# A change to a kernel

A Trainium2 kernel in raw Bass. Each change is traced through the code before it is run; then its result is given, and at the end why.

## The inputs

From the reference program:

~~~python
D_MODEL = 1024
BATCH = 1
SEQ = 512
DEPTH = 1
CHUNK = 64
N_MEM = 256
EPS = 1e-6
ROPE_THETA = 10000.0
NEG = -1e30
A_HEADS = 4
A_DK = 64
A_DV = 2 * A_DK
A_QK_W = A_HEADS * 2 * A_DK
A_WIDTH = A_HEADS * A_DV
Q_BLOCK = 128
B_HEADS = 8
B_DH = 64
B_WIDTH = B_HEADS * B_DH
B_LEFT_CHUNKS = 8
B_MAX_REL = 256
X_HEADS = 4
X_DH = D_MODEL // X_HEADS
D_FF = -(-(8 * D_MODEL) // (3 * 256)) * 256
OFF_QA = 0
OFF_KA = OFF_QA + A_QK_W
OFF_VA = OFF_KA + A_QK_W
OFF_QB = OFF_VA + A_WIDTH
OFF_KB = OFF_QB + B_WIDTH
OFF_VB = OFF_KB + B_WIDTH
OFF_GA = OFF_VB + B_WIDTH
OFF_GB = OFF_GA + D_MODEL
IN_COLS = OFF_GB + D_MODEL
GRID_W = 64
CTX_LEN = 256
D_HYENA = 512
D_GLA = D_MODEL - D_HYENA
GLA_HEADS = 4
GLA_DK = D_GLA // 2
GLA_DV = D_GLA
GLA_HEAD_DK = GLA_DK // GLA_HEADS
GLA_HEAD_DV = GLA_DV // GLA_HEADS
GATE_RANK = 16
GATE_NORMALIZER = 16.0
GLA_CHUNK = 64
SHORT_CONV = 3
FILTER_EMB = 33
FILTER_BANDS = (FILTER_EMB - 1) // 2
FILTER_HIDDEN = 64
FAST_DECAY_PCT = 0.3
def setup_inputs(seed=0):
    out = dict(first_inputs(seed))
    for name, value in second_inputs(seed + 1).items():
        if name != "x":
            out[name + "_2"] = value
    return out
def setup_inputs(seed=0):
    import zlib
    import numpy as np
    out = dict(_drawn_inputs(seed))
    spreads = {}
    factors = {'lam_k1': 3.595,
     'lam_q2': 3.807,
     'rel_bias': 8.0,
     'norm_cross_g': 8.0,
     'norm_mem_g': 6.595,
     'ctx_2': 3.68,
     'c_ctx_2': 4.791,
     'conv_b_2': 3.777,
     'gk_b_fwd_2': 8.0,
     'gk_w_bwd_2': 3.787,
     'gk_b_bwd_2': 8.0,
     'gla_norm_2': 8.0,
     'norm_ffn_g': 5.65,
     'norm_mlp_2': 3.799}
    for name, (base, spread) in spreads.items():
        noise = np.random.default_rng([zlib.crc32(name.encode()), seed]).standard_normal(out[name].shape)
        drawn = base * np.exp(spread * noise) if base else spread * noise
        out[name] = __import__('jax').numpy.asarray(drawn.astype(out[name].dtype))
    for name, factor in factors.items():
        out[name] = (out[name] * factor).astype(out[name].dtype)
    return out
~~~

## The kernel

This version passes the check below. Parts that the changes do not touch are left out, as marked.

~~~python
import collections
from contextlib import ExitStack
import concourse.bass as bass
import numpy as np
from concourse import mybir
ALU = mybir.AluOpType
ACT = mybir.ActivationFunctionType
AX = mybir.AxisListType
F32 = mybir.dt.float32
F32R = mybir.dt.float32r
P = 128
D = 1024
DT = D // P
S = 512
# ... lines 15 to 30 left out
HT = D_HY // P
# ... lines 32 to 43 left out
WEAVE = [("hyp", i) for i in HYP_FIRST] + [("us", i) for i in range(4)] + [("hyp", i) for i in HYP_LAST]
PAIRS = 2
UU_BANK = {0: 5, 4: 6, 2: 3, 6: 4, 1: 2, 5: 0, 3: 7, 7: 1}
UNFOLD = (("hyp", 6, 0, 2, 8, 0), ("hyp", 10, 1, 3, 2, 1), ("hyp", 7, 6, 4, 3, 4), ("hyp", 11, 7, 5, 6, 5))
COS_AT, SIN_AT = (0, 1, 8, 2), (4, 5, 3, 6)
# ... lines 49 to 67 left out
class Stage:
    def __init__(self, name, n, kt, source, ring=(0, 1, 2), wide=False, gives=None):
        self.name, self.n, self.kt, self.source, self.ring = name, n, kt, source, ring
        self.wide = wide
        self.gives = gives or (lambda i: True)
# ... lines 73 to 77 left out
class Own:
    def __init__(self, eng, sem):
        self.eng, self.sem, self.n = eng, sem, 0
    def mark(self, ins):
        ins.then_inc(self.sem, 1)
        self.n += 1
    def settle(self):
        self.eng.wait_ge(self.sem, self.n)
    def step(self, ins):
        self.mark(ins)
        self.settle()
def build(nc, t, out):
    ctx = ExitStack()
    with ctx:
        top = [16896]
        def place(name, shape, dt=F32, at=None):
            size = int(np.prod(shape[1:])) * 4
            if at is None:
# ... lines 96 to 113 left out
        tmp = [place(f"tmp{i}", [P, S]) for i in range(4)]
# ... lines 115 to 233 left out
        us = [[z(f"us{p}{i}", kb, [P, S]) for i, kb in enumerate(places)]
# ... lines 235 to 243 left out
        ps = ctx.enter_context(nc.psum_tensor("ps", [P, 8, S], F32))
        def bank(i, n=S, m=P):
# ... lines 246 to 266 left out
        w_m1, w_m2 = t["w_mlp1_2"][0], t["w_mlp2_2"][0]
        gates_slab = w_in2.rearrange("(k p) n -> p k n", p=P)[:, :, N_IN_2 - 2 * RANK:N_IN_2]
        stages = [
            Stage("ra", 4, DT, row_pairs(w_in, 0), (0, 1, 2, 5), True),
            Stage("rb", 4, DT, columns(w_in, c0=4), (6, 0, 1, 2)),
            Stage("va", 4, DT, row_pairs(w_in, 8 * P), (3, 4, 7, 5), True),
            Stage("vb", 4, DT, row_pairs(w_in, 20 * P), (0, 1, 2, 6), True),
            Stage("qkb", 8, DT, columns(w_in, c0=12), (0, 1)),
            Stage("gate", 16, DT, columns(w_in, c0=24), (0, 1)),
            Stage("up", 16, 4, pairs(up_a, up_b)),
            Stage("out", 8, DT, columns(t["w_out"][0]), (1, 2, 0)),
            Stage("mk", 8, DT, columns(w_ckv)),
            Stage("mv", 8, DT, row_pairs(w_ckv, 8 * P), (3, 4, 5, 6), True, lambda i: i % 4 >= 2),
            Stage("cq", 8, DT, columns(t["w_cq"][0]), (0, 1)),
            Stage("co", 8, DT, columns(t["w_co"][0]), (0, 1, 5)),
            Stage("gu", 44, DT, pairs(gu[:, :, 0:D_FF], gu[:, :, D_FF:2 * D_FF])),
            Stage("dn0", 8, 8, columns(t["w_down"][0], 0, 8)),
            Stage("dn1", 8, 7, columns(t["w_down"][0], 8, 7), gives=lambda i: False),
            Stage("dn2", 8, 7, columns(t["w_down"][0], 15, 7)),
            Stage("sp", 2, DT, lambda i: t["k_spec"][i]),
            Stage("qp", 2, DT, columns(w_in2, c0=12), (3, 4)),
            Stage("ogp", 4, DT, columns(w_in2, c0=20), (0, 1)),
            Stage("grp", 1, DT, lambda i: gates_slab, (2,)),
# ... lines 290 to 296 stand in the diff
            Stage("m2_0", 8, DT, columns(w_m2, 0)),
            Stage("m1_2", 8, DT, columns(w_m1, c0=16)),
            Stage("m2_1", 8, DT, columns(w_m2, 8)),
            Stage("m1_3", 8, DT, columns(w_m1, c0=24)),
            Stage("m2_2", 8, DT, columns(w_m2, 16)),
            Stage("m2_3", 8, DT, columns(w_m2, 24)),
        ]
        st = {s_.name: s_ for s_ in stages}
        order = []
        for s_ in stages:
            if s_.name == "hyp":
                order += [(st[name], i) for name, i in WEAVE]
            elif s_.name == "ogp":
                order += [(s_, 0), (s_, 1), (st["grp"], 0), (s_, 2), (s_, 3)]
            elif s_.name == "dn1":
                order += [(st[name], i) for i in range(s_.n) for name in ("dn1", "dn2")]
            elif s_.name not in ("us", "grp", "dn2"):
                order += [(s_, i) for i in range(s_.n)]
        U_ = [Unit(s_, i, u) for u, (s_, i) in enumerate(order)]
        at = {(un.stage.name, un.i): un for un in U_}
        outs, in_bank, made = 0, {}, collections.Counter()
        halves = Stage("uu", 8, 2, None)
        def spectra(p, cos_u, sin_u):
            nonlocal outs
            for k, u in ((p, cos_u), (4 + p, sin_u), (p + 2, cos_u), (6 + p, sin_u)):
                one = at["uu", k] = Unit(halves, k, u)
                one.out, one.bank = outs, UU_BANK[k]
                outs += 1
                in_bank[one.bank] = outs
# ... lines 326 to 335 stand in the diff
            if un.stage.name == "sp":
                made_here = [Unit(parts[un.i], i, un.u) for i in range(HT)]
            for one in made_here:
                at[one.stage.name, one.i] = one
                one.out, one.bank = outs, one.stage.ring[made[one.stage.name] % len(one.stage.ring)]
                made[one.stage.name] += 1
                one.free = in_bank.get(one.bank, 0)
# ... lines 343 to 349 stand in the diff
        OPEN_BANK, SWAP_BANK = (3, 4, 6, 7), (3, 7, 3, 7, 3, 7, 3, 6)
        def first_u(name):
            return at[name, 0].u
        def first_out(name):
            return at[name, 0].out
        width = lambda s_: 2 * RANK if s_.name == "grp" else P
        def three(slab):
            return slab[:, :, None, 0:2 * RANK].to_broadcast([P, DT, 3, 2 * RANK])
        def quarters(slab):
            return slab[:].rearrange("p k (f c) -> p k f c", f=4)
        slab_in = [sem(f"slab_in{i}") for i in range(SLOTS)]
        high_done = sem("high_done")
        low_done = sem("low_done")
        unit_done = sem("unit_done")
        bank_free = sem("bank_free")
        res = {n: sem("res_" + n) for n in
               ("up", "out", "co", "gu", "dn2", "wo", "m1", "m2_3")}
        table_ok = sem("table_ok")
        GAIN_OK, REL_OK, LAM_OK, VEC_OK, BIAS_OK = 1, 2, 4, 5, 6
        tok_in, const_in, vec_in, tables_in = (
            sem(n) for n in ("tok_in", "const_in", "vec_in", "tables_in"))
        tok_q = [tok_in] + [sem(f"tok_in{i}") for i in range(1, DT // 2)]
# ... lines 372 to 391 left out
        y_ok, silu_done, side_in, own_v, own_a, mod_ok = (
            sem(n) for n in ("y_ok", "silu_done", "side_in", "own_v", "own_a", "mod_ok"))
# ... lines 394 to 414 left out
        w_ok, wt_mm, wt_h, wt_l, y_t, y_h, y_l, yt_mm, y2_ok = (
            sem(n) for n in ("w_ok", "wt_mm", "wt_h", "wt_l", "y_t", "y_h", "y_l", "yt_mm", "y2_ok"))
# ... lines 417 to 459 left out
        FILL = [(at[name, i], p) for name, i in WEAVE for p in ((0, 1) if name == "hyp" and i not in HYP_LAST else (None,))]
# ... lines 461 to 463 left out
        US_COPIED = (HT + 3, HT + 6)
# ... lines 465 to 480 left out
        def _(sp):
            sp.dma_start(ident[:], t["k_square"][0]).then_inc(tok_in, 16)
            sp.dma_start(gain_rows[:], t["norm_mix_g"].rearrange("a (n p) -> (a n) p", p=P)).then_inc(tok_in, 16)
            def load_ada(h):
                if h == 0:
                    sp.wait_ge(pv_done["c"], X_HEADS)
                if h == 2:
                    sp.wait_ge(unit_done, first_u("gu"))
# ... lines 489 to 516 left out
            sp.wait_ge(unit_done, first_u("up"))
            sp.dma_start(memtok[:], t["mem"][0].rearrange("(t p) d -> p t d", p=P)).then_inc(side_in, 16)
            load(at["up", 3].u, at["cq", 3].u)
            sp.wait_ge(bank_free, first_out("cq"))
            sp.dma_start(ctxtok[:], t["ctx_2"][0].rearrange("(t p) d -> p t d", p=P)).then_inc(side_in, 16)
            load(at["cq", 3].u, at["ogp", 2].u)
            sp.wait_ge(const_in, CONSTS_IN)
            for f in range(4):
                for d, name in enumerate(("gk_w_fwd_2", "gk_w_bwd_2")):
                    at_row = 2 * RANK * f + d * RANK
                    sp.dma_start(gate_raw[at_row:at_row + RANK, d, :], t[name][0]).then_inc(gate_in, 16)
            load(at["ogp", 2].u, first_u("kp"))
            sp.wait_ge(md_ok, 2 * DT)
            sp.dma_start(masks[:], t["k_tri"]).then_inc(gate_in, 16)
            sp.dma_start(reset[:], t["k_reset"]).then_inc(gate_in, 16)
            load(first_u("kp"), len(U_))
            for tt in range(ST):
                if tt % 2:
                    sp.wait_ge(fin_act, tt // 2 + 1)
                else:
                    sp.wait_ge(fin_dve, tt // 2 + 1)
                sp.dma_start(out[0][tt * P:(tt + 1) * P, :], final[:, tt, :]).then_inc(fin_out, 16)
            sp.wait_ge(fin_out, 64)
        @block.gpsimd
        def _(pool):
# ... lines 542 to 548 stand in the diff
                pool.tensor_tensor(us[p][3][:], us[p][3][:], kr, ALU.mult).then_inc(const_in, 1)
            def sine_difference():
                kr, ks = spec[:, COS_AT[3], :], spec[:, SIN_AT[3], :]
                pool.wait_ge(const_in, US_MADE + 6)
                pool.tensor_tensor(us[1][2][:], us[1][2][:], us[1][1][:], ALU.subtract).then_inc(const_in, 1)
                pool.wait_ge(const_in, US_MADE + 7)
                pool.tensor_tensor(us[1][1][:], us[1][2][:], ks, ALU.mult).then_inc(const_in, 1)
                pool.tensor_tensor(us[1][2][:], us[1][2][:], kr, ALU.mult).then_inc(const_in, 1)
            for un in U_:
                s_, n = un.stage, width(un.stage)
                pool.wait_ge(high_done, un.u + 1)
                if s_.name == "grp":
                    pool.tensor_tensor(quarters(WH[un.slot])[:, :, 3, :], raw[un.slot][:, :, 0:n],
                                       quarters(WH[un.slot].bitcast(F32))[:, :, 0, :], ALU.subtract).then_inc(low_done, 1)
                else:
                    pool.tensor_tensor(WL[un.slot][:, 0:s_.kt, 0:n], raw[un.slot][:, 0:s_.kt, 0:n],
                                       WH[un.slot][:, 0:s_.kt, 0:n].bitcast(F32),
                                       ALU.subtract).then_inc(low_done, 1)
                if s_.name in ("gu", "dn0", "dn1") and 3 <= un.u - first_u("gu") <= 2 * FT + 1 and (un.u - first_u("gu")) % 2:
                    p = (un.u - first_u("gu") - 3) // 2
                    pool.wait_ge(silu_done, 2 * p + 1)
                    pool.tensor_tensor(tmp[p % 3][:], tmp[p % 3][:], r[:], ALU.mult).then_inc(silu_done, 1)
                if un is at["qp", 0]:
                    pool.memset(gate_raw[:], 0.0).then_inc(const_in, 1)
                for n, (name, i, one, two, less, both) in enumerate(UNFOLD):
                    if un is at[name, i]:
                        if n == 0:
                            pool.wait_ge(bank_free, at["sb", 3].out + 1)
                        pool.tensor_tensor(spec[:, less, :], spec[:, one, :], spec[:, two, :], ALU.subtract).then_inc(const_in, 1)
                        pool.wait_ge(const_in, CONSTS_IN + 2 * n + 1)
                        pool.tensor_tensor(spec[:, both, :], spec[:, one, :], spec[:, two, :], ALU.add).then_inc(const_in, 1)
                        pool.wait_ge(const_in, CONSTS_IN + 2 * n + 2)
                if un is at["us", 3]:
# ... lines 582 to 588 stand in the diff
                    pool.dma_start(bias_dram[:, :], rel_ext[:]).then_inc(rel_moved, 16)
                if un.u == 6:
                    pool.wait_ge(rel_moved, 16)
                    pool.dma_start(bias_t[:], bass.AP(bias_dram, MAX_REL - P + 1, [[1, P], [768, B_HEADS], [1, S]])).then_inc(rel_moved, 16)
        @block.scalar
        def _(act):
            own = Own(act, own_a)
            def high(u):
                if u >= len(U_):
                    return
                un = U_[u]
                act.wait_ge(slab_in[un.slot], un.turn * 16 + 16)
                if u >= SLOTS:
                    act.wait_ge(unit_done, u - SLOTS + 1)
                s_, n = un.stage, width(un.stage)
                if s_.name == "grp":
                    act.activation(quarters(WH[un.slot])[:, :, 0:3, :], three(raw[un.slot]), ACT.Copy).then_inc(high_done, 1)
                    return
                act.activation(WH[un.slot][:, 0:s_.kt, 0:n], raw[un.slot][:, 0:s_.kt, 0:n],
                               ACT.Copy).then_inc(high_done, 1)
            def follow(name, after=None, lo=0):
                for i in range(lo, st[name].n):
                    high(at[name, i].u + SLOTS)
# ... lines 612 to 663 left out
            def swapped(k):
# ... lines 665 to 667 left out
                else:
                    act.wait_ge(unit_done, un.u + 1)
# ... lines 670 to 779 left out
            def query_high(un):
                if un.i >= 4:
                    act.wait_ge(scored["c"], 4 * (un.i // 2 - 1))
                act.wait_ge(unit_done, un.u + 1)
# ... lines 784 to 937 left out
                act.activation(last[:, g, :], a[:, 0:S].rearrange("p (n c) -> p n c", c=CHUNK)[:, :, edge],
                               ACT.Exp, scale=LOG_SCALE)
                act.wait_ge(g_arg, g + 1)
                act.activation(arg[g % 2][:], arg[g % 2][:], ACT.Exp, scale=LOG_SCALE).then_inc(g_ex, 1)
            def keep_kend(g):
                act.wait_ge(kend_mm, g + 1)
                act.activation(kendT[g][:], bank(7).rearrange("p (t c) -> p t c", c=P), ACT.Copy)
                act.activation(kendcT[g][:], bank(2, MEM).rearrange("p (t c) -> p t c", c=P), ACT.Copy).then_inc(kend_kept, 1)
            def conv_middle(un):
                tile = un.i
                if tile >= 8:
                    if tile < 10:
                        act.wait_ge(g_done, 4)
                    else:
                        act.wait_ge(w_ok, tile - 9)
                dst = x0c[:, tile, :] if tile < 4 else wk[:, tile - 4, :] if tile < 8 else tmp[2 + tile % 2][:]
                act.activation(dst, bank(un.bank), ACT.Identity, scale=vcol("conv_w_2", 12 + tile),
                               bias=vcol("conv_b_2", tile)).then_inc(conv_t, 1)
            def keep_o(j):
                act.wait_ge(o_mm, 2 * j + 2)
                for h in (2 * j, 2 * j + 1):
                    act.activation(o2[h % 2][:], bank(O_BANK[h]), ACT.Square).then_inc(o_sq, 1)
# ... lines 960 to 966 stand in the diff
                if sines:
                    act.wait_ge(unit_done, un.u + 1)
                    act.activation(us[p][2][:], bank(UU_BANK[first + 2]), ACT.Copy).then_inc(wt_h, 1)
            def high_Y(k):
                for c, (banks, places) in enumerate(zip(folded(k), ((k, 4 + k), (2 + k, 6 + k)))):
                    act.wait_ge(y_t, PAIRS * k + c + 1)
                    for b, q in zip(banks, places):
                        act.activation(YH[:, q, :], bank(b), ACT.Copy).then_inc(y_h, 1)
            for name, i in (("ogp", 0), ("ogp", 1), ("grp", 0), ("ogp", 2), ("ogp", 3)):
                high(at[name, i].u + SLOTS)
                if (name, i) == ("ogp", 1):
                    act.wait_ge(gate_in, GATES_IN)
                    act.activation(gate_w[:], gate_raw[:], ACT.Copy).then_inc(gate_h, 1)
                    act.dma_start(x_dram[:], x[:]).then_inc(x_moved, 16)
            soft(0)
            high(at["kp", 0].u + SLOTS)
            soft(1)
            high(at["kp", 1].u + SLOTS)
            soft(2)
            high(at["vp", 0].u + SLOTS)
            soft(3)
            high(at["vp", 1].u + SLOTS)
            exps(0)
            exps(1)
            high(at["vp", 2].u + SLOTS)
            exps(2)
            exps(3)
            high(at["vp", 3].u + SLOTS)
            for s_ in range(len(FILL) + 1):
# ... lines 996 to 1001 stand in the diff
                        conv_middle(un)
                if s_ in KEND_STEP:
                    keep_kend(KEND_STEP.index(s_))
                if s_ in O_STEP:
                    keep_o(O_STEP.index(s_))
                if s_ == 8:
                    act.wait_ge(bank_free, at["ogp", 3].out + 1)
                    for k in range(HT):
                        act.activation(og[:, k, :], og[:, k, :], ACT.Silu).then_inc(own_a, 1)
                    own.n += HT
                if s_ == 9:
                    root_table()
                for tt in range(HT):
# ... lines 1015 to 1025 stand in the diff
                        act.activation(yH[:, HT + k, :], og[:, k, :], ACT.Copy).then_inc(og_h, 1)
            high_Y(1)
            follow("inv")
            act.wait_ge(x_moved, 16)
            act.dma_start(x[:], x_dram[:]).then_inc(x_moved, 16)
            for c in range(HT):
                act.wait_ge(yc_ok, c + 1)
                act.activation(yH[:, c, :], tmp[2 + c % 2][:], ACT.Copy).then_inc(yc_h, 1)
            root_table()
            follow("wo", squared)
            act.wait_ge(stat_v, stat_no["mlp2"] + 1)
            act.activation(tok_r[:, 0:4], tok_r[:, 0:4], ACT.Sqrt).then_inc(tok_rr, 1)
            modulate(16, lambda k: mod[:, 24 + k, 0:1], hH)
            def last_tile(un):
                if un is last_un:
                    return
                squared(un)
                if un.i >= 2:
                    act.wait_ge(fin_t, un.i - 1)
                act.activation(tmp[2 + un.i % 2][:], x[:, un.i, :], ACT.Identity, scale=vcol("norm_final_2", un.i)).then_inc(fin_h, 1)
            def hidden_high(q):
                def one(un):
                    act.wait_ge(bank_free, un.out + 1)
# ... lines 1049 to 1069 left out
        def _(pe):
# ... lines 1071 to 1090 left out
            def unit(un, rh, rl, n=S, m=P, extra=None):
# ... lines 1092 to 1094 left out
                for dst, rh_, rl_, n_ in [(bank(un.bank, n, m), rh, rl, n)] + ([extra(un)] if extra else []):
                    k, kt = 0, un.stage.kt
                    for w, a in ((WH, rh_), (WH, rl_), (WL, rh_)):
                        if w is WL:
# ... lines 1099 to 1102 left out
                ins.then_inc(unit_done, 1)
            def half(un, part, rh, rl):
# ... lines 1105 to 1112 left out
                if part:
                    ins.then_inc(unit_done, 1)
# ... lines 1115 to 1118 left out
            def piece(un, rh, rl, some, c0, kt):
# ... lines 1120 to 1123 left out
                if c == kt - 1:
                    ins.then_inc(unit_done, 1)
# ... lines 1126 to 1148 left out
            def units(name, rh, rl, n=S, lo=0, hi=None):
                for i in range(lo, st[name].n if hi is None else hi):
# ... lines 1151 to 1169 left out
            def start_high(c, k, between=()):
                wh = wide(WH[rope_units[c].slot])
                for a in (hH, hL):
                    if a is hL:
                        for tile in between:
                            token_tile(tile)
                    for j in range(4):
                        pe.matmul(bank(rope_units[j].bank), wh[:, k, j * P:(j + 1) * P], a[:, 2 * c + k, :],
                                  start=(c == 0 and k == 0 and a is hH), stop=False)
            def start_low(c):
# ... lines 1180 to 1185 left out
                ins.then_inc(unit_done, 1)
# ... lines 1187 to 1203 left out
            for j in range(4):
                for w, a in ((wh, hH), (wh, hL), (wl, hH)):
                    for k in (0, 1):
                        ins = pe.matmul(bank(rope_units[j].bank), w[:, k, j * P:(j + 1) * P], a[:, 6 + k, :],
                                        start=False, stop=(w is wl and k == 1))
                ins.then_inc(v_done if j < 3 else unit_done, 1)
# ... lines 1210 to 1221 left out
            def values(name, parts, lo=0):
                for c in range(4):
# ... lines 1224 to 1229 left out
                    if c < 3:
# ... lines 1231 to 1243 left out
                        ins.then_inc(unit_done, 1)
                        continue
                    pe.wait_ge(low_done, un.u + 1)
                    for n, (b, high_low, tt) in enumerate(parts):
                        for e, w in ((0, wh), (1, wh), (0, wl)):
                            for k in (0, 1):
                                ins = pe.matmul(bank(b), high_low[e][:, 2 * c + k, tt * P:(tt + 1) * P], w[:, k, :],
                                                start=False, stop=(w is wl and k == 1))
                        ins.then_inc(unit_done if n == len(parts) - 1 else v_done, 1)
            def tokens(name, hl, n, lo=0):
                banks = [at[name, lo + i].bank for i in range(4) if at[name, lo + i].bank is not None]
# ... lines 1255 to 1487 left out
            def part_down(un):
# ... lines 1489 to 1493 left out
                for e, (w, a) in enumerate(((WH, fH), (WH, fL), (WL, fH))):
                    if w is WL:
# ... lines 1496 to 1499 left out
                ins.then_inc(unit_done, 1)
# ... lines 1501 to 1529 left out
            def spectrum(name, i):
# ... lines 1531 to 1534 left out
                for w, a in ((WH, abH), (WH, abL), (WL, abH)):
                    if w is WL:
# ... lines 1537 to 1541 left out
                ins.then_inc(spec_done if i < HT - 1 else unit_done, 1)
# ... lines 1543 to 1583 left out
            def ranks(un):
# ... lines 1585 to 1591 left out
                ins.then_inc(unit_done, 1)
# ... lines 1593 to 1672 left out
                ins.then_inc(o_mm, 1)
            def turn_head(h):
                pe.wait_ge(gh_scaled, h + 1)
                if h:
                    pe.wait_ge(gh_y, h)
                else:
                    pe.wait_ge(state_ok, 4)
                for b in range(ST):
                    c = slice(b * P, (b + 1) * P)
                    ins = pe.transpose(ps[:, 7, c], oT[h % 2][:, c], ident[:])
                ins.then_inc(gh_turned, 1)
            def turn_w(tt):
                if tt >= 2:
                    pe.wait_ge(wt_l, tt - 1)
                else:
                    pe.wait_ge(gh_scaled, 2)
                    pe.wait_ge(w_ok, HT)
                for i in range(HT):
                    ins = pe.transpose(ps[:, 5 + tt % 2, i * P:(i + 1) * P], wk[:, i, MEM * (tt % 2) + tt // 2:MEM * (tt % 2 + 1):2], ident[:])
                ins.then_inc(wt_mm, 1)
            def half_spectra(un):
                pe.wait_ge(high_done, un.u + 1)
# ... lines 1695 to 1701 stand in the diff
                        pe.wait_ge(gh_y, G_HEADS)
                    for w, a in ((WH, wtH), (WH, wtL), (WL, wtH)):
                        if w is WL:
                            pe.wait_ge(low_done, un.u + 1)
                        for q in (2 * e, 2 * e + 1):
                            ins = pe.matmul(bank(b), w[un.slot][:, q, :], a[:, q, :], start=(k == 0), stop=(k == 5))
                            k += 1
                    ins.then_inc(unit_done if e else spec_done, 1)
            for s_, (un, part) in enumerate(FILL):
                if s_ in KEND_STEP:
                    turn_kend(KEND_STEP.index(s_))
                if s_ in STATE_STEP:
                    states(STATE_STEP.index(s_))
                if s_ in FB_STEP:
                    scores_gla(FB_STEP.index(s_))
                if s_ in O_STEP:
                    weigh_gla(O_STEP.index(s_))
                if s_ in HEAD_STEP:
                    turn_head(HEAD_STEP.index(s_))
                for tt in range(HT):
                    if TURN_STEP[tt] == s_:
                        turn_w(tt)
# ... lines 1724 to 1730 stand in the diff
            def inverse(e, q, c):
                un = at["inv", e]
                for j, b in enumerate((5 + e, 3 + e)):
                    for n, (w, a) in enumerate(((WH, YH), (WH, YL), (WL, YH))):
                        ins = pe.matmul(bank(b), w[un.slot][:, 4 * j + q, :], a[:, 4 * e + q, :],
                                        start=(c == 0 and n == 0), stop=(c == 3 and n == 2))
                if c == 3:
                    ins.then_inc(unit_done, 1)
            pe.wait_ge(y_l, 2 * PAIRS)
            for e in range(2):
                un = at["inv", e]
                pe.wait_ge(high_done, un.u + 1)
                pe.wait_ge(bank_free, un.free)
                for n, (w, a) in enumerate(((WH, YH), (WH, YL), (WL, YH))):
                    if w is WL:
                        pe.wait_ge(low_done, un.u + 1)
                    for q in (0, 2):
                        for j, b in enumerate((5 + e, 3 + e)):
                            pe.matmul(bank(b), w[un.slot][:, 4 * j + q, :], a[:, 4 * e + q, :],
                                      start=(n == 0 and q == 0), stop=False)
            for n, (e, q, c) in enumerate(((0, 1, 2), (1, 1, 2), (0, 3, 3), (1, 3, 3))):
                pe.wait_ge(y_l, 2 * PAIRS + n + 1)
# ... lines 1753 to 1817 left out
            last_half(0, WL, mH[1], last=True).then_inc(unit_done, 1)
# ... lines 1819 to 1825 left out
            last_half(1, WL, mH[1], last=True).then_inc(unit_done, 1)
# ... lines 1827 to 1829 left out
        def _(dve):
# ... lines 1831 to 1833 left out
            def each(name, one, lo=0, hi=None):
                for i in range(lo, st[name].n if hi is None else hi):
# ... lines 1836 to 1869 left out
            for k in range(8):
# ... lines 1871 to 1873 left out
                else:
                    dve.wait_ge(unit_done, un.u + 1)
                dve.wait_ge(rot_done, k + 1)
                own.mark(dve.tensor_tensor(tmp[2][:], bank(SWAP_BANK[k]), rope[:, 1, :], ALU.mult))
# ... lines 1878 to 1891 left out
            def times_r(dst, rr=r, n=S):
                def one(un):
                    dve.wait_ge(unit_done, un.u + 1)
                    dve.tensor_tensor(dst(un.i), bank(un.bank, n), rr[:, 0:n], ALU.mult).then_inc(bank_free, 1)
                return one
            def values(name, done, dsts, lo=0, first=0, last=None):
                n = len(dsts)
                banks = [at[name, lo + i].bank for i in range(4) if at[name, lo + i].bank is not None]
                for i, (dst, b, scale, frees) in enumerate(dsts):
                    b = banks.pop(0) if b is None else b
                    if not first <= i < (n if last is None else last):
# ... lines 1903 to 1905 left out
                    else:
                        dve.wait_ge(unit_done, at[name, lo + 3].u + 1)
# ... lines 1908 to 2012 left out
            for k in range(DT):
                for j in range(2):
                    un = at["up", 2 * k + j]
                    dve.wait_ge(unit_done, un.u + 1)
# ... lines 2017 to 2030 left out
            def residual(name, scale=None, g=None, squares=True, done=None, second=None, after=None, ahead=None, hi=None):
                if squares:
                    own.step(dve.memset(acc[:], 0.0))
                def one(un):
                    xm = x[:, un.i, :]
                    dve.wait_ge(unit_done, un.u + 1)
                    if scale is None:
# ... lines 2038 to 2051 left out
                    if g:
                        dve.wait_ge(res_high[done], un.i + 1)
                        low(xm, vcol(g, un.i), hH[:, un.i, :], hL[:, un.i, :]).then_inc(res[done], 1)
                        if un.i < DT - 1:
                            dve.wait_ge(res_sq[done], un.i + 1)
                            own.settle()
                            own.mark(dve.tensor_tensor(acc[:], acc[:], tmp[un.i % 2][:], ALU.add))
                        return
                    dve.wait_ge(res_sq[done], (2 if second else 1) * (un.i + 1))
                    if second:
                        own.mark(dve.tensor_tensor(acc2[:], acc2[:], tmp[2 + un.i % 2][:], ALU.add))
# ... lines 2063 to 2071 left out
            def key_tile(un):
                b = bank(un.bank, MEM)
                dve.wait_ge(unit_done, un.u + 1)
# ... lines 2075 to 2160 left out
            for p in range(FT):
                gate_un, up_un = at["gu", 2 * p], at["gu", 2 * p + 1]
                dve.wait_ge(unit_done, gate_un.u + 1)
                dve.tensor_tensor(tmp[p % 3][:], bank(gate_un.bank), r[:], ALU.mult).then_inc(bank_free, 1)
                ada_ops(9 * p - 6, 9 * p - 1)
                dve.wait_ge(unit_done, up_un.u + 1)
# ... lines 2167 to 2175 left out
                if p >= FT - DT:
                    k = p - (FT - DT)
                    own.mark(dve.tensor_tensor(ctxT[:, k, :], ctxT[:, k, :], rc[:], ALU.mult))
# ... lines 2179 to 2191 left out
            def filter_rows(un_i):
                tt = un_i // 2
                if un_i % 2 == 0:
                    dve.wait_ge(filt_in, 16 * 15)
                    dve.wait_ge(f_out, tt + 1)
                    for j in range(2):
                        own.mark(dve.tensor_tensor(hb[j][:], bank((3, 6)[tt % 2] + j), decay[:, tt, :], ALU.mult))
# ... lines 2199 to 2214 left out
            def modulation():
# ... lines 2216 to 2224 left out
                for c, (name, m, col) in enumerate((("norm_mix_2", 8, 0), ("norm_mix_2", 8, 1), ("norm_mlp_2", 32, 0))):
                    own.mark(dve.scalar_tensor_tensor(gain[:, c, :], mod[:, m:m + DT, col], 1.0,
# ... lines 2227 to 2261 left out
            own.mark(dve.tensor_scalar(tok_r[:, 0:4], ps[:, 7, 0:4], 1.0 / D, EPS, ALU.mult, ALU.add))
            own.step(dve.tensor_scalar(tok_r[:, 4:8], ps[:, 7, 4:8], 1.0 / D, None, ALU.mult))
            dve.wait_ge(stat_sum, stat_no["mix2"] + 1)
            own.mark(dve.scalar_tensor_tensor(tok_r[:, 0:4], ps[:, 4, 0:4], 1.0 / D, tok_r[:, 0:4], ALU.mult, ALU.add))
# ... lines 2266 to 2293 left out
            def copy_unit(name, i, dst, scale=1.0, also=None, m=P):
                un = at[name, i]
                dve.wait_ge(unit_done, un.u + 1)
                ins = dve.tensor_scalar(dst, bank(un.bank, S, m), scale, None, ALU.mult)
                if also is not None:
# ... lines 2299 to 2310 left out
            dve.wait_ge(unit_done, grp.u + 1)
            own.mark(dve.tensor_copy(gr[:, 0:S], bank(grp.bank)))
# ... lines 2313 to 2323 left out
            def sums(g):
# ... lines 2325 to 2327 left out
                if g < 2:
                    own.mark(dve.tensor_tensor_scan(a[:, 0:S], reset[:], b[:, 0:S], 0.0, ALU.mult, ALU.add))
                else:
                    own.mark(dve.tensor_tensor_scan(a[:, 0:S][:, ::-1], reset[:], b[:, 0:S][:, ::-1], 0.0, ALU.mult, ALU.add))
# ... lines 2332 to 2375 left out
            for h in range(2):
                own.mark(dve.memset(att[h][:], 0.0))
# ... lines 2378 to 2401 left out
            def masked(j):
# ... lines 2403 to 2405 left out
                for h in range(2):
                    own.mark(dve.tensor_tensor(tmp[h][:].rearrange("p (d b c) -> p d b c", d=2, c=CHUNK),
# ... lines 2408 to 2410 left out
                for h in range(2):
                    for e in range(2):
# ... lines 2413 to 2416 left out
                        if e == 0:
                            own.mark(ins)
# ... lines 2419 to 2421 left out
            def norm_heads(j):
                pair = head_r4[:, 2 * j:2 * j + 2, :]
                for h in (2 * j, 2 * j + 1):
                    dve.wait_ge(o_sq, h + 1)
                    own.mark(dve.tensor_reduce(head_r4[:, h, :], o2[h % 2][:].rearrange("p (b c) -> p b c", c=P), AX.X, ALU.add))
                own.settle()
                own.step(dve.tensor_scalar(pair, pair, 1.0 / P, EPS, ALU.mult, ALU.add))
                dve.reciprocal(pair, pair).then_inc(gh_v, 1)
                dve.wait_ge(gh_r, j + 1)
                for h in (2 * j, 2 * j + 1):
                    dve.tensor_tensor(oT[h % 2][:].rearrange("p (b c) -> p b c", c=P),
                                      bank(O_BANK[h]).rearrange("p (b c) -> p b c", c=P),
                                      head_r4[:, h, :, None].to_broadcast([P, ST, P]), ALU.mult).then_inc(gh_scaled, 1)
            def gate_head(h):
                dve.wait_ge(gh_turned, h + 1)
                dve.scalar_tensor_tensor(og[:, h, :], bank(7), vcol("gla_norm_2"), og[:, h, :], ALU.mult, ALU.mult).then_inc(gh_y, 1)
            def low_w(tt):
                dve.wait_ge(wt_h, tt + 1)
                rest(bank(5 + tt % 2), wtH[:, tt, :], wtL[:, tt, :]).then_inc(wt_l, 1)
            def low_Y(k, n):
                b = (folded(k)[0] + folded(k)[1])[n]
                q = (0, 4, 2, 6)[n] + k
                dve.wait_ge(y_h, 4 * k + n + 1)
# ... lines 2445 to 2452 stand in the diff
                return dve.tensor_tensor(dst, src, spec[:, table[k], :], ALU.mult)
            def folds(p):
                c0, c2, s0, s2 = (bank(UU_BANK[k]) for k in (p, p + 2, 4 + p, 6 + p))
                dve.wait_ge(bank_free, at["uu", 4 + p].out + 1)
                dve.tensor_tensor(s0, tmp[0][:], s2, ALU.add).then_inc(bank_free, 1)
                dve.tensor_tensor(s2, tmp[0][:], s2, ALU.subtract).then_inc(y_t, 1)
                dve.tensor_tensor(c0, tmp[1][:], c2, ALU.subtract).then_inc(bank_free, 1)
                if p == PAIRS - 1:
                    for n in range(2):
                        low_Y(p, n)
                dve.tensor_tensor(c2, tmp[1][:], c2, ALU.add).then_inc(y_t, 1)
                dve.wait_ge(bank_free, at["uu", 6 + p].out + 1)
                dve.wait_ge(y_t, PAIRS * p + 2)
            def first_products():
# ... lines 2467 to 2478 stand in the diff
                own.mark(dve.tensor_tensor(tmp[0][:], s0, us[0][4][:], ALU.subtract))
                dve.wait_ge(const_in, US_MADE + 3)
                own.step(dve.tensor_tensor(tmp[1][:], c0, us[0][3][:], ALU.add))
                dve.tensor_tensor(s2, tmp[3][:], s2, ALU.subtract).then_inc(bank_free, 1)
                dve.tensor_tensor(c2, c2, tmp[2][:], ALU.add).then_inc(bank_free, 1)
                folds(0)
            def second_products():
                c0, c2, s0, s2 = (bank(UU_BANK[k]) for k in (1, 3, 5, 7))
                sums(1)
                own.mark(times(s2, c0, 1, COS_AT))
                own.step(times(c0, c0, 1, SIN_AT))
                dve.wait_ge(const_in, US_MADE + 5)
                own.mark(dve.tensor_tensor(tmp[0][:], s2, us[1][4][:], ALU.subtract))
                dve.wait_ge(const_in, US_MADE + 6)
                own.step(dve.tensor_tensor(tmp[1][:], c0, us[1][3][:], ALU.add))
                own.mark(times(s2, c2, 3, COS_AT))
                own.step(times(c2, c2, 3, SIN_AT))
                conv(at["hyp", 3])
                dve.wait_ge(const_in, US_MADE + 8)
                dve.tensor_tensor(s2, s2, us[1][1][:], ALU.subtract).then_inc(bank_free, 1)
                dve.wait_ge(const_in, US_MADE + 9)
                dve.tensor_tensor(c2, c2, us[1][2][:], ALU.add).then_inc(bank_free, 1)
                folds(1)
            for s_ in range(len(FILL) + 1):
                un = ended_at(s_)
                if s_ in FB_STEP:
# ... lines 2505 to 2510 stand in the diff
                    chain(STATE_STEP.index(s_))
                if s_ in O_STEP:
                    norm_heads(O_STEP.index(s_))
# ... lines 2514 to 2524 stand in the diff
            dve.wait_ge(y_l, 4 * PAIRS)
            for k in range(HT):
                dve.wait_ge(og_h, k + 1)
                dve.tensor_tensor(yL[:, HT + k, :], og[:, k, :], yH[:, HT + k, :].bitcast(F32), ALU.subtract).then_inc(y2_ok, 1)
            for e in range(2):
                dve.wait_ge(unit_done, at["inv", e].u + 1)
                dve.tensor_copy(yt[:, 2 * e, :], bank(5 + e))
                dve.tensor_copy(yt[:, 2 * e + 1, :], bank(3 + e)).then_inc(bank_free, 1)
            dve.wait_ge(filter_norm_ok, NRM_ROOT)
            def by_token(a):
                return a.rearrange("p (j m e) -> p j m e", j=2, e=2)
            def low_half(c):
                dve.wait_ge(yc_h, c + 1)
                dve.tensor_tensor(yL[:, c, :], tmp[2 + c % 2][:], yH[:, c, :].bitcast(F32), ALU.subtract).then_inc(y2_ok, 1)
            for c in range(HT):
                if c >= 2:
                    dve.wait_ge(y2_ok, HT + c - 1)
                if c:
                    dve.wait_ge(yc_ok, c)
                dve.wait_ge(yt_mm, c + 1)
                own.step(dve.scalar_tensor_tensor(by_token(tmp[1][:]), bank(3 + c).rearrange("p (e j m) -> p j m e", e=2, j=2),
                                                  nrm[:, c:c + 1], by_token(wk[:, c, :]), ALU.mult, ALU.add))
# ... lines 2547 to 2553 left out
            def rescale(k):
                own.mark(dve.scalar_tensor_tensor(x[:, k, :], x[:, k, :], vcol("norm_final_g", k), bank(7), ALU.mult, ALU.mult))
# ... lines 2556 to 2571 left out
            def hidden(q):
                for i in range(DT):
                    un = at[f"m1_{q}", i]
                    dve.wait_ge(unit_done, un.u + 1)
# ... lines 2576 to 2589 left out
            for e, some in enumerate(token_half):
                dve.wait_ge(unit_done, last_un.u + 1 + e)
# ... lines 2592 to 2610 left out
def tables():
# ... lines 2612 to 2648 left out
    return {"k_square": f(square), "k_tri": f(tri), "k_rope": f(rope_m), "k_inv": f(inverse),
            "k_spec": f(spectrum), "k_z": f(z_m[:, in_halves]), "k_decay": f(decay_m[in_halves]), "k_reset": f(reset_m)}
# ... lines 2651 to 2679 left out
~~~

## The check

Each version is built for the chip and then run in the instruction-level simulator with its race detector on. The run must end, and the outputs must be finite and agree with the reference within bounds. A version can fail by a data race, a semaphore race, a deadlock, NaN or inf, wrong values, a read of memory that it has not written, or a refusal by the build. The simulator fills memory that was never written with NaN and refuses most reads of bytes that still belong to an earlier tile.

## Change 1, to the kernel above

~~~diff
--- before.py
+++ after.py
@@ -290,7 +290,7 @@
             Stage("kp", 2, DT, columns(w_in2, c0=14), (2, 0)),
             Stage("vp", 4, DT, row_pairs(w_in2, 16 * P), (1, 4, 0, 3), True),
             Stage("hyp", 12, DT, columns(w_in2), (1, 0)),
-            Stage("us", 4, 4, lambda i: t["k_spec"][1 - i % 2][:, 4 * (i // 2):4 * (i // 2) + 4, :], gives=lambda i: False),
+            Stage("us", 4, 4, lambda i: t["k_spec"][i % 2][:, 4 * (i // 2):4 * (i // 2) + 4, :], gives=lambda i: False),
             Stage("inv", 2, 8, lambda i: t["k_inv"][i], (5, 6)),
             Stage("wo", 8, DT, columns(t["w_out_2"][0])),
         ] + [Stage(f"m1_{q}", 8, DT, columns(w_m1, c0=8 * q)) for q in (0, 1)] + [
@@ -326,10 +326,10 @@
         parts = [Stage("sa", HT, 2, None), Stage("sb", HT, 2, None, (1, 2, 0))]
         for un in U_:
             if un.stage.name == "us":
-                base = 4 * (un.i % 2 == 0) + un.i // 2
+                base = 4 * (un.i % 2) + un.i // 2
                 un.free = max(in_bank.get(UU_BANK[k], 0) for k in (base, base + 2))
                 if un.i == 1:
-                    spectra(0, un.u, un.u - 1)
+                    spectra(0, un.u - 1, un.u)
             if not un.stage.gives(un.i):
                 continue
             made_here = [un]
@@ -343,7 +343,7 @@
                 outs += 1
                 in_bank[one.bank] = outs
             if un is at["hyp", 3]:
-                spectra(1, at["us", 3].u, at["us", 2].u)
+                spectra(1, at["us", 2].u, at["us", 3].u)
         SUMS_AT = 22
         down = [at["dn0", j] if j < DT else at[f"dn{1 + j % 2}", (j - DT) // 2] for j in range(3 * DT)]
         rope_units = [at[name, i] for name in ("ra", "rb") for i in range(4)]
@@ -542,7 +542,7 @@
             pool.memset(ones[:], 1.0).then_inc(const_in, 1)
             def sine_sum(p):
                 kr, ks = spec[:, COS_AT[p], :], spec[:, SIN_AT[p], :]
-                pool.wait_ge(wt_h, US_COPIED[p] - 1)
+                pool.wait_ge(wt_h, US_COPIED[p])
                 pool.tensor_tensor(us[p][3][:], us[p][1][:], us[p][2][:], ALU.add).then_inc(const_in, 1)
                 pool.wait_ge(const_in, US_MADE + 3 * p + 1)
                 pool.tensor_tensor(us[p][4][:], us[p][3][:], ks, ALU.mult).then_inc(const_in, 1)
@@ -582,7 +582,7 @@
                     sine_sum(0)
                 if un is at["hyp", 2]:
                     sine_sum(1)
-                if un is at["hyp", 3]:
+                if un is at["inv", 0]:
                     sine_difference()
                 if un.u == 5:
                     pool.wait_ge(table_ok, REL_OK)
@@ -960,7 +960,7 @@
                 act.wait_ge(gh_v, j + 1)
                 act.activation(head_r4[:, 2 * j:2 * j + 2, :], head_r4[:, 2 * j:2 * j + 2, :], ACT.Sqrt).then_inc(gh_r, 1)
             def keep_spectra(un):
-                p, sines = un.i // 2, un.i % 2 == 0
+                p, sines = un.i // 2, un.i % 2
                 first = 4 * sines + p
                 act.wait_ge(spec_done, 2 * (HT - 1) + un.i + 1)
                 act.activation(us[p][1 if sines else 0][:], bank(UU_BANK[first]), ACT.Copy).then_inc(wt_h, 1)
@@ -996,6 +996,8 @@
                 un = ended_at(s_)
                 if un and un.stage.name == "us":
                     keep_spectra(un)
+                if un is at["hyp", 2]:
+                    high_Y(0)
                 if un:
                     high(un.u + SLOTS)
                     if un.stage.name == "hyp":
@@ -1015,11 +1017,9 @@
                     if TURN_STEP[tt] == s_:
                         act.wait_ge(wt_mm, tt + 1)
                         act.activation(wtH[:, tt, :], bank(5 + tt % 2), ACT.Copy).then_inc(wt_h, 1)
-                if un is at["us", 3]:
+                if un is at["hyp", 2]:
                     for c in range(HT):
                         act.activation(wk[:, c, :], wk[:, c, :], ACT.Identity, scale=vcol("hyena_bias_2", c))
-                if un is at["hyp", 2]:
-                    high_Y(0)
                 if un is at["hyp", 3]:
                     act.wait_ge(gh_y, G_HEADS)
                     for k in range(HT):
@@ -1695,7 +1695,7 @@
                 pe.wait_ge(wt_l, HT)
                 pe.wait_ge(bank_free, un.free)
                 for e in range(2):
-                    b, k = UU_BANK[4 * (un.i % 2 == 0) + un.i // 2 + 2 * e], 0
+                    b, k = UU_BANK[4 * (un.i % 2) + un.i // 2 + 2 * e], 0
                     if b in (2, 3):
                         pe.wait_ge(gh_scaled, G_HEADS)
                     if b == 7:
@@ -1724,7 +1724,7 @@
                 if un.stage.name == "us":
                     half_spectra(un)
                 elif part is None:
-                    pe.wait_ge(wt_h, US_COPIED[1] - 1)
+                    pe.wait_ge(wt_h, US_COPIED[1])
                     unit(un, hH, hL)
                 else:
                     half(un, part, hH, hL)
@@ -2445,8 +2445,8 @@
                 rest(bank(b), YH[:, q, :], YL[:, q, :]).then_inc(y_l, 1)
             def sums(p):
                 c0, c2 = bank(UU_BANK[p]), bank(UU_BANK[p + 2])
-                dve.wait_ge(wt_h, US_COPIED[p])
-                dve.wait_ge(unit_done, at["us", 2 * p + 1].u + 1)
+                dve.wait_ge(wt_h, US_COPIED[p] - 2)
+                dve.wait_ge(unit_done, at["us", 2 * p].u + 1)
                 own.mark(dve.tensor_tensor(c0, us[p][0][:], c2, ALU.add))
                 own.step(dve.tensor_tensor(c2, us[p][0][:], c2, ALU.subtract))
             def times(dst, src, k, table):
@@ -2467,12 +2467,14 @@
                 c0, c2, s0, s2 = (bank(UU_BANK[k]) for k in (0, 2, 4, 6))
                 dve.wait_ge(const_in, US_MADE)
                 sums(0)
+                own.mark(times(tmp[3][:], c2, 2, COS_AT))
+                own.mark(times(c2, c2, 2, SIN_AT))
+                gate_head(3)
+                dve.wait_ge(wt_h, US_COPIED[0] - 1)
                 own.mark(times(s0, c0, 0, COS_AT))
                 own.mark(times(c0, c0, 0, SIN_AT))
+                dve.wait_ge(unit_done, at["us", 1].u + 1)
                 own.step(dve.tensor_tensor(s2, s2, us[0][1][:], ALU.subtract))
-                gate_head(3)
-                own.mark(times(tmp[3][:], c2, 2, COS_AT))
-                own.mark(times(c2, c2, 2, SIN_AT))
                 own.mark(times(tmp[2][:], s2, 2, COS_AT))
                 own.step(times(s2, s2, 2, SIN_AT))
                 dve.wait_ge(const_in, US_MADE + 2)
@@ -2505,6 +2507,9 @@
                     masked(FB_STEP.index(s_))
                 if s_ in HEAD_STEP[:3]:
                     gate_head(HEAD_STEP.index(s_))
+                if un is at["hyp", 2]:
+                    for n in range(2 * PAIRS):
+                        low_Y(0, n)
                 if un and un.stage.name == "hyp" and un is not at["hyp", 3]:
                     conv(un)
                 if s_ in STATE_STEP:
@@ -2514,11 +2519,9 @@
                 for tt in range(HT):
                     if TURN_STEP[tt] == s_:
                         low_w(tt)
-                if un is at["us", 1]:
+                if un is at["us", 0]:
                     first_products()
                 if un is at["hyp", 2]:
-                    for n in range(2 * PAIRS):
-                        low_Y(0, n)
                     second_products()
             for n in range(2, 2 * PAIRS):
                 low_Y(1, n)
~~~

### Trace

1. The diff, in order.
 - Stage "us": slab i takes `k_spec[i % 2]`, so cosines come on even i.
 - `base`, `un.free` and `spectra(0, ...)`: even i takes UU keys p, p+2 and odd i takes 4+p, 6+p.
 - `spectra(1, ...)`: cosine unit us2, sine unit us3.
 - Pool `sine_sum`: waits wt_h at `US_COPIED[p]` instead of one less.
 - Pool `sine_difference`: moves from hyp 3 to inv 0.
 - ScalarE `keep_spectra`: sines are odd i.
 - ScalarE: `high_Y(0)` goes ahead of `high` and `conv_middle` for hyp 2; the wk scaling moves from us3 to hyp 2.
 - PE `half_spectra`: banks follow the new base.
 - PE hyp tail: waits wt_h 10 instead of 9.
 - DVE `sums`: waits `US_COPIED[p] - 2` and the even unit.
 - DVE `first_products`: reordered, with new waits, run after us0.
 - DVE `low_Y(0, n)`: ahead of the conv of hyp 2.

2. Banks. UU_BANK gives us0 → keys 0, 2 → banks 5, 3; us1 → keys 4, 6 → banks 6, 4; us2 → keys 1, 3 → banks 2, 7; us3 → keys 5, 7 → banks 0, 1. The slabs match: us0 and us2 read `k_spec[0]`, us1 and us3 read `k_spec[1]`, and column halves still go by i // 2. `spectra(0, un.u - 1, un.u)` at us1 names us0 as cosine and us1 as sine. Closed.

3. Values of wt_h. Four turns give 4 (`act.activation(wtH...).then_inc(wt_h, 1)`). `keep_spectra` then gives:
 - us0: us[0][0] from bank 5 → 5.
 - us1: us[0][1] from bank 6 → 6; after `act.wait_ge(unit_done, un.u + 1)`, us[0][2] from bank 4 → 7.
 - us2: us[1][0] from bank 2 → 8.
 - us3: us[1][1] from bank 0 → 9, us[1][2] from bank 1 → 10.
 `US_COPIED = (HT + 3, HT + 6)` is (7, 10) and agrees with these totals.

4. Does Pool read its copies too early? `sine_sum(0)` waits 7 and `sine_sum(1)` waits 10, and in each the last sine copy is exactly that increment. Both operands, us[p][1] and us[p][2], are complete. Closed.

5. `sine_difference` at inv 0. Pool first waits high_done for inv 0. ScalarE issues that high no later than the ended hyp 3 entry, through `high(un.u + SLOTS)`, which comes before `high_Y(1)`. `second_products` waits for US_MADE + 8 after `conv(at["hyp", 3])`, and ScalarE reaches that conv's middle without needing `second_products`. The counts run 7, 8, 9 after `wait_ge(const_in, US_MADE + 6)`, as before. No cycle appears in the printed lines.

6. PE waits. us0 bank 3 takes `gh_scaled, G_HEADS`; us2 bank 2 takes the same and bank 7 takes `gh_y, G_HEADS`. The fourth gh_y increment comes from `gate_head(3)` in `first_products`, which follows only `sums(0)` (wt_h 5, unit_done of us0) and two products. us1 does not wait on gh_y, so us2 is not caught in a cycle through it. The values of HEAD_STEP and O_STEP are left out; whether gh_scaled can reach 4 before us0 ends on PE rests on them.

7. The hyp tail. hyp 2 takes ring entry 10 % 2 = 0 → bank 1, and hyp 3 takes bank 0. These are now us3's banks; both copies are complete at wt_h 10, which PE awaits. In `second_products`, `times(s2, c0, 1, COS_AT)` writes bank 1 after hyp 2's conv, hence after wt_h 10. `sums(1)` waits 8, which is the copy of bank 2, and unit_done of us2. Closed.

8. `sums(0)`: wt_h 7 - 2 = 5 and unit_done of us0. It writes bank 5, whose ScalarE copy is the fifth increment, and bank 3, which ScalarE does not read in `keep_spectra`. Closed by `dve.wait_ge(wt_h, US_COPIED[p] - 2)`.

9. `first_products` after that. `times(tmp[3][:], c2, ...)` and `times(c2, c2, ...)` touch bank 3 only. Then `dve.wait_ge(wt_h, US_COPIED[0] - 1)` is 6: bank 6 has been copied to us[0][1]. `times(s0, c0, ...)` writes bank 6, which is ordered after that copy. PE finished bank 6 before the copy, through spec_done. Closed for bank 6.

10. Next come `dve.wait_ge(unit_done, at["us", 1].u + 1)` and `dve.tensor_tensor(s2, s2, us[0][1][:], ALU.subtract)`. s2 is UU_BANK[6] = bank 4, read and written in place. Has ScalarE finished reading bank 4? Its copy is `act.wait_ge(unit_done, un.u + 1)` followed by `act.activation(us[p][2][:], bank(UU_BANK[first + 2]), ACT.Copy)` with first = 4, so bank 4, and it raises wt_h to 7. DVE has waited only for 6. Both engines are released by the same PE increment on unit_done, and nothing printed between them waits for 7: the first later wait that implies it is `const_in, US_MADE + 2`, which follows `sine_sum(0)` but stands after the s2 write.

11. Did the earlier order cover this? There `sums(0)` waited for `US_COPIED[0]` = 7 in full, before any write to s2. The change splits that wait into 5 and 6 and drops the seventh. The Trainium skill (PSUM page) says ScalarE and VectorE on one bank and quadrant at once collide, reads against reads included; here there is also a write against a read of the same bytes. If DVE wins, us[0][2] receives the difference instead of the raw sine half.

12. Remaining places. `high_Y(0)` no longer follows the unit_done wait for hyp 2, but the y_t waits cover the banks. `low_Y(0, n)` waits y_h n + 1, and ScalarE issues those before `conv_middle` of hyp 2, so DVE's conv is not starved. The wk scaling still precedes `high_Y(1)`. bank_free counts in `folds(0)` are unchanged: s2 and c2, then s0 and c0.

13. Weighing. The one fault met is on bank 4: DVE's in-place subtraction against ScalarE's copy into us[0][2], with no semaphore between them on any schedule. It is reached before any wrong value could be compared at an output, and a race detector flags missing order whatever the timing. The forecast is a data race.

Verdict before the run: it fails with a data race (chance of passing: 4 in 100).

### Result

The version failed with a data race.

~~~text
PsumBankConflict: PSUM bank conflict (core 0): DVE READ(ps) and the earlier Activation READ(ps) both use PSUM bank 4, partitions 0-31, and nothing orders them: the earlier instruction is Activation instruction #765 and engine DVE is only synchronized with Activation instructions through #764.
Prior Instruction I-3162 : ACT Activation wait:S[unit_done]>=191 out=[dt.float32@us02_234_set:[[512, 128], [1, 512]]] in=[dt.float32@ps_set+2048:[[4096, 128], [1, 512]], 0, 1, 0] func=ActivationFunctionType.Copy  update:S[wt_h]++1
Current Instruction I-14288 : DVE TensorTensor wait:S[unit_done]>=191 out=[dt.float32@ps_set+2048:[[4096, 128], [1, 512]]] in=[dt.float32@ps_set+2048:[[4096, 128], [1, 512]], dt.float32@us01_233_set:[[512, 128], [1, 512]]] op=AluOpType.subtract  update:S[own_v]++1
~~~

## Trying a fix

Step 10 found it. Both instructions in the message start on unit_done 191: Activation I-3162, the bank 4 copy raising wt_h to 7, and DVE I-14288, the subtraction into bank 4. DVE knows Activation only through #764. It needs wt_h `US_COPIED[0]` there, which leaves the earlier products early.

~~~diff
--- before.py
+++ after.py
@@ -2475,4 +2475,5 @@
                 own.mark(times(c0, c0, 0, SIN_AT))
                 dve.wait_ge(unit_done, at["us", 1].u + 1)
+                dve.wait_ge(wt_h, US_COPIED[0])
                 own.step(dve.tensor_tensor(s2, s2, us[0][1][:], ALU.subtract))
                 own.mark(times(tmp[2][:], s2, 2, COS_AT))
~~~

The seventh wt_h increment completes with the bank 4 copy, so the subtraction and every later write to that bank follow it. ScalarE's copy waits only for us1 on PE, which needs none of these products, so no cycle should arise. In `second_products` the sine banks are protected by PE's wait for 10. A later fault could still show around the moved `high_Y(0)` or `sine_difference`, whose surroundings are partly left out; passing is likely. Chance of passing: 87 in 100.

The patched version passed the check.

The run confirms that the added wait for 7 is enough in the simulator, with the moved `high_Y(0)` and `sine_difference` passing alongside rather than tested alone; the patched version was not run on a chip. It cures the fault. The `unit_done` wait that it keeps is redundant, because ScalarE's copy already waits for us1. It gives up only the unsafe overlap with that copy; the early products stay early.

## Why change 1 failed

The deciding rule is that two engines may not be at one PSUM bank and quadrant at once, reads included; it comes from the Trainium skill's PSUM page, which also reports wrong data. Before the change, the full wait in `sums(0)` protected these lines. A chip would be exposed whenever the two overlap (not run); the in-place write could also overwrite the source of the copy.

The trace in hindsight. The forecast was right. Step 10 decided it. Step 11 expected the in-place write to matter too; the message reports the read pair, which that step's rule also covered. The patched version settles for the simulator what step 6 left open and what the try still doubted of steps 5 and 12, including the moved `sine_difference`, the wait on gh_scaled and the earlier `high_Y(0)`. Step 6 named its dependence on the left-out HEAD_STEP and O_STEP. Its "follows only" is not right: `dve.wait_ge(const_in, US_MADE)` stands ahead of `sums(0)` in `first_products`, so `gate_head(3)` also follows that count from Pool. Steps 5 and 7 leaned on SLOTS and HYP_LAST, also left out, without saying so; the try's sentence on `second_products` leans on HYP_LAST in the same way.

To carry over. When one full semaphore wait is split into earlier partial waits, list every PSUM bank and quadrant that the consumer then touches and match each to the count raised by the other engine's last earlier access to it, read or write. A wait on the producer both engines share does not order those two engines.
